# A change to a kernel

A Trainium2 kernel in Tile for eight cores. Each change is traced through the code before it is run; then its result is given, and at the end why.

## The inputs

From the reference program:

~~~python
D_MODEL = 2048
BATCH = 1
SEQ = 512
DEPTH = 1
CHUNK = 64
HEAD_DIM = 128
N_HEADS_SB = 8
N_HEADS_FOX = 8
W_SB = N_HEADS_SB * HEAD_DIM
W_FOX = N_HEADS_FOX * HEAD_DIM
MIX_WIDTH = W_SB + W_FOX
IN_COLS = 3 * W_SB + 3 * W_FOX + N_HEADS_FOX
D_FF = 4 * D_MODEL
Q_BLOCK = 128
EPS = 1e-6
kernel_name = "hybrid_stickbreaking_fox_block"
_drawn_inputs = setup_float32
def setup_float32(seed: int = 0) -> dict:
    key = jax.random.key(0)
    ks = jax.random.split(key, 12)
    f32 = jnp.float32
    x = jax.random.normal(ks[0], (BATCH, SEQ, D_MODEL), f32)
    g_attn = 1.0 + 0.05 * jax.random.normal(ks[1], (DEPTH, D_MODEL), f32)
    w_in = jax.random.normal(ks[2], (DEPTH, D_MODEL, IN_COLS), f32) * D_MODEL ** -0.5
    b_f = jax.random.uniform(ks[3], (DEPTH, N_HEADS_FOX), f32, 1.0, 4.0)
    g_out_sb = 1.0 + 0.05 * jax.random.normal(ks[4], (DEPTH, W_SB), f32)
    g_out_fox = 1.0 + 0.05 * jax.random.normal(ks[5], (DEPTH, W_FOX), f32)
    w_out = jax.random.normal(ks[6], (DEPTH, MIX_WIDTH, D_MODEL), f32) * MIX_WIDTH ** -0.5
    g_mlp = 1.0 + 0.05 * jax.random.normal(ks[7], (DEPTH, D_MODEL), f32)
    w_up = jax.random.normal(ks[8], (DEPTH, D_MODEL, D_FF), f32) * D_MODEL ** -0.5
    w_down = jax.random.normal(ks[9], (DEPTH, D_FF, D_MODEL), f32) * D_FF ** -0.5
    g_final = 1.0 + 0.05 * jax.random.normal(ks[10], (D_MODEL,), f32)
    return {"x": x, "g_attn": g_attn, "w_in": w_in, "b_f": b_f,
            "g_out_sb": g_out_sb, "g_out_fox": g_out_fox, "w_out": w_out,
            "g_mlp": g_mlp, "w_up": w_up, "w_down": w_down, "g_final": g_final}
def setup_float32(seed=0):
    import zlib
    import numpy as np
    out = dict(_drawn_inputs(seed))
    spreads = {}
    factors = {}
    for name, (base, spread) in spreads.items():
        noise = np.random.default_rng([zlib.crc32(name.encode()), seed]).standard_normal(out[name].shape)
        drawn = base * np.exp(spread * noise) if base else spread * noise
        out[name] = __import__('jax').numpy.asarray(drawn.astype(out[name].dtype))
    for name, factor in factors.items():
        out[name] = (out[name] * factor).astype(out[name].dtype)
    return out
def setup_inputs():
    return {k: jnp.asarray(v).astype(jnp.bfloat16) for k, v in setup_float32(0).items()}
~~~

## The kernel

This version passes the check below.

~~~python
import numpy as np
from concourse import mybir, bass
BF = mybir.dt.bfloat16
F32 = mybir.dt.float32
ACT = mybir.ActivationFunctionType
OP = mybir.AluOpType
AX = mybir.AxisListType
EPS = 1e-6
SCALE = 128 ** -0.5
BIG = -1.0e30
def input_shard_spec():
    a = ("core_a", "core_b", "hbm")
    return {"w_up": (None, None, a), "w_down": (None, a, None)}
def kernel(tc, ins, outs):
    nc = tc.nc
    x, w_in, w_out = ins["x"], ins["w_in"], ins["w_out"]
    w_up, w_down = ins["w_up"], ins["w_down"]
    out = outs[0]
    G8 = [list(range(8))]
    sp_pid = nc.sync.partition_id()
    tab = np.zeros((128, 16), np.float32)
    for p in range(128):
        tab[p, p % 16] = 1.0
    tab_d = nc.inline_tensor(tab)
    from contextlib import ExitStack
    es = ExitStack()
    with es:
        cp = es.enter_context(tc.sbuf_pool(name="cp", bufs=1))
        wp = es.enter_context(tc.sbuf_pool(name="wp", bufs=1))
        rp = es.enter_context(tc.sbuf_pool(name="rp", bufs=1))
        sp = es.enter_context(tc.sbuf_pool(name="sp", bufs=2))
        pp = es.enter_context(tc.psum_pool(name="pp", bufs=1))
        def ps(shape, dt=F32):
            return pp.tile(shape, dt, tag="mm", name="mm", bufs=2)
        def pz(shape, dt=F32):
            return pp.tile(shape, dt, tag="pz", name="pz", bufs=4)
        def pt_(shape, dt=F32):
            return pp.tile(shape, dt, tag="pt", name="pt", bufs=2)
        nc.scalar.preload_act_table_set("natural_log_exp_and_others")
        es.enter_context(tc.manual_schedule(engines={mybir.EngineType.PE, mybir.EngineType.DVE, mybir.EngineType.Activation, mybir.EngineType.SP}))
        early = tc.sbuf_pool(name="early", bufs=1)
        ep = early.__enter__()
        xr = cp.tile([128, 2048], BF, name="xr")
        nc.sync.dma_start(out=xr[0:64, :],
                          in_=x[0].rearrange("(b c t) d -> b c t d", b=4, c=8)[:, bass.ds(sp_pid, 1)]
                          .rearrange("b o t d -> b (o t) d"))
        xs0 = ep.tile([128, 16, 64], BF, name="xs0")
        def load_w(dst, col, n=128, parts=1, sel=None):
            st = 16 // parts
            for a in range(0, 16, st) if sel is None else (sel * st,):
                nc.sync.dma_start(
                    out=dst[:, a:a + st, :],
                    in_=w_in[0, a * 128:(a + st) * 128, bass.ds(sp_pid * n + col, n)]
                    .rearrange("(k p) c -> p k c", p=128))
        wq_s = ep.tile([128, 16, 128], BF, name="wq_s")
        wk_s = ep.tile([128, 16, 128], BF, name="wk_s")
        wq_f = ep.tile([128, 16, 128], BF, name="wq_f")
        wk_f = ep.tile([128, 16, 128], BF, name="wk_f")
        wvf = ep.tile([128, 16, 129], BF, name="wvf")
        wvs = ep.tile([128, 16, 128], BF, name="wvs")
        grow = cp.tile([50, 128], BF, name="grow")
        nc.scalar.dma_start(out=grow[0:16, :], in_=ins["g_attn"][0].rearrange("(k p) -> k p", p=128))
        nc.scalar.dma_start(out=grow[16:32, :], in_=ins["g_mlp"][0].rearrange("(k p) -> k p", p=128))
        nc.scalar.dma_start(out=grow[34:50, :], in_=ins["g_final"][:].rearrange("(k p) -> k p", p=128))
        load_w(wq_s[:], 0, parts=2)
        load_w(wk_s[:], 1024, parts=2, sel=0)
        tabs = cp.tile([128, 16], F32, name="tabs")
        bfr = cp.tile([128, 1], BF, name="bfr")
        wo = wp.tile([128, 2, 2048], BF, name="wo")
        wu = [wp.tile([128, 16, 256], BF, name=f"wu{c}") for c in range(4)]
        def loads_1():
            load_w(wk_s[:], 1024, parts=2, sel=1)
        def loads_2():
            load_w(wq_f[:], 3072)
            load_w(wvf[:, :, 0:128], 5120)
            nc.sync.dma_start(out=grow[32:33, :], in_=ins["g_out_sb"][0:1, bass.ds(sp_pid * 128, 128)])
            nc.sync.dma_start(out=grow[33:34, :], in_=ins["g_out_fox"][0:1, bass.ds(sp_pid * 128, 128)])
            load_w(wvf[:, :, 128:129], 6144, 1)
            nc.sync.dma_start(out=bfr[:], in_=ins["b_f"][0, bass.ds(sp_pid, 1)].partition_broadcast(128))
            load_w(wk_f[:], 4096)
            load_w(wvs[:], 2048)
            nc.sync.dma_start(out=tabs[:], in_=tab_d[:])
            nc.sync.dma_start(out=wo[:, 0, :], in_=w_out[0, bass.ds(sp_pid * 128, 128), :])
            nc.sync.dma_start(out=wo[:, 1, :], in_=w_out[0, bass.ds(sp_pid * 128 + 1024, 128), :])
            for c in range(4):
                nc.sync.dma_start(out=wu[c][:], in_=w_up[0, :, c * 256:(c + 1) * 256].rearrange("(k p) c -> p k c", p=128))
        wz = cp.tile([128, 512], BF, name="wz")
        nc.vector.memset(wz[:], 0.0)
        nc.vector.memset(xr[64:128, :], 0.0)
        g = nc.gpsimd
        ones = cp.tile([128, 128], BF, name="ones")
        g.memset(ones[:], 1.0)
        ident = cp.tile([128, 128], BF, name="ident")
        g.affine_select(out=ident[:], in_=ones[:], pattern=[[-1, 128]], compare_op=OP.is_equal,
                        fill=0.0, base=0, channel_multiplier=1)
        onesf = cp.tile([128, 128], F32, name="onesf")
        g.memset(onesf[:], 1.0)
        identf = cp.tile([128, 128], F32, name="identf")
        g.affine_select(out=identf[:], in_=onesf[:], pattern=[[-1, 128]], compare_op=OP.is_equal,
                        fill=0.0, base=0, channel_multiplier=1)
        epsb = cp.tile([128, 1], F32, name="epsb")
        g.memset(epsb[:], EPS)
        zer = cp.tile([128, 512], BF, name="zer")
        g.memset(zer[:], 0.0)
        nones = cp.tile([128, 128], BF, name="nones")
        g.memset(nones[:], -1.0)
        ntx = cp.tile([128, 128], BF, name="ntx")
        g.affine_select(out=ntx[:], in_=nones[:], pattern=[[1, 128]], compare_op=OP.is_ge,
                        fill=0.0, base=0, channel_multiplier=-1)
        mq = cp.tile([128, 128], BF, name="mq")
        g.affine_select(out=mq[:], in_=zer[:, 0:128], pattern=[[-1, 128]], compare_op=OP.is_ge,
                        fill=BIG, base=0, channel_multiplier=1)
        negm = cp.tile([128, 2, 256], BF, name="negm")
        g.affine_select(out=negm[:], in_=zer[:].rearrange("p (a b) -> p a b", a=2), pattern=[[-128, 2], [1, 256]],
                        compare_op=OP.is_gt, fill=BIG, base=0, channel_multiplier=-1)
        ntri = cp.tile([128, 128], BF, name="ntri")
        g.affine_select(out=ntri[:], in_=nones[:], pattern=[[-1, 128]], compare_op=OP.is_ge,
                        fill=0.0, base=0, channel_multiplier=1)
        rsel = cp.tile([128, 2, 128], BF, name="rsel")
        for b in range(2):
            g.memset(rsel[:, b, :], 0.0)
            for r in range(b, 4, 2):
                g.affine_select(out=rsel[:, b, :], in_=rsel[:, b, :], pattern=[[0, 128]], compare_op=OP.not_equal,
                                fill=1.0, base=-r, channel_multiplier=1)
        tmask = cp.tile([128, 16], F32, name="tmask")
        g.affine_select(out=tmask[:], in_=onesf[:, 0:16], pattern=[[-8, 16]], compare_op=OP.is_ge,
                        fill=0.0, base=0, channel_multiplier=1)
        g.affine_select(out=tmask[:], in_=tmask[:], pattern=[[8, 16]], compare_op=OP.is_ge,
                        fill=0.0, base=7, channel_multiplier=-1)
        bf32 = cp.tile([128, 1], F32, name="bf32")
        esel = cp.tile([128, 16], BF, name="esel")
        def warm(n, w=512):
            if n:
                p = pt_([128, 512])
                for _ in range(n):
                    nc.tensor.matmul(p[:, 0:w], lhsT=wz[:, 0:128], rhs=wz[:, 0:w], start=True, stop=True)
        warm(7)
        gT = cp.tile([128, 16], F32, name="gT")
        gp = pt_([128, 64], BF)
        nc.tensor.transpose(gp[:, 0:16], grow[0:16, :], ident[0:16, 0:16])
        nc.vector.tensor_copy(gT[:], gp[:, 0:16])
        hh = [rp.tile([128, 2, 8, 16, 16], BF, name=f"hh{h}") for h in range(2)]
        xrT = cp.tile([128, 16, 64], BF, name="xrT")
        def hview(pc):
            return hh[pc // 2][:, pc % 2].rearrange("p r a c -> p r (a c)")
        def hT(k, b0, b1):
            v = hview(k // 4).rearrange("p r (k b t) -> p k b r t", k=4, b=4)[:, k % 4]
            return v[:, b0] if b1 == b0 + 1 else v[:, b0:b1]
        hC = ep.tile([128, 16, 4, 128], BF, name="hC")
        def relayout(pc):
            nc.vector.tensor_copy(
                hC[:, pc * 4:pc * 4 + 4].rearrange("p k b (r t) -> p (k b) r t", r=8),
                hview(pc).rearrange("p r (kb t) -> p kb r t", t=16))
        def norm_x(cc):
            sq = ep.tile([128, 16, 64], BF, name="xsq")
            tmp = ep.tile([128, 16, 64], F32, name="xtmp")
            tp = []
            for a in range(4):
                p = pz([128, 8, 64])
                for k in range(8):
                    kk = (a % 2) * 8 + k
                    nc.tensor.matmul(p[:, k, :], lhsT=xr[:, kk * 128:(kk + 1) * 128], rhs=ident[:, 0:64],
                                     start=(k == 0), stop=True, skip_group_check=True)
                w = slice((a % 2) * 8, (a % 2) * 8 + 8)
                if a < 2:
                    nc.scalar.activation(sq[:, w, :], p[:], ACT.Square)
                else:
                    nc.vector.tensor_tensor(out=tmp[:, w, :], in0=p[:],
                                            in1=gT[:, w].unsqueeze(2).to_broadcast([128, 8, 64]), op=OP.mult)
                    tp.append(p)
            pss = pt_([128, 64])
            for k in range(16):
                nc.tensor.matmul(pss[:], lhsT=ones[:], rhs=sq[:, k, :], start=(k == 0), stop=(k == 15))
            rl = ep.tile([128, 64], F32, name="rl")
            nc.scalar.activation(rl[:], pss[:], ACT.Ln, bias=epsb[:], scale=1.0 / 2048)
            rb = ep.tile([128, 64], F32, name="rb")
            nc.scalar.activation(rb[:], rl[:], ACT.Exp, scale=-0.5)
            for pc in range(4):
                w = slice(pc * 4, pc * 4 + 4)
                nc.vector.tensor_tensor(out=xs0[:, w, :], in0=tmp[:, w, :],
                                        in1=rb[:].unsqueeze(1).to_broadcast([128, 4, 64]), op=OP.mult)
                inc = cc.remote_dma_broadcast_einops(hview(pc), xs0[:, w, :].rearrange("p k f -> p (k f)"),
                                                     remote_sem=cc.sems[8 + pc], repeat="R p f -> S p R f")
                cc.wait_inc(cc.sems[8 + pc], inc, acquire=[hview(pc)])
                if pc == 1:
                    nc.vector.tensor_copy(wk_s[0:1, 8, 0:1], xs0[0:1, 7, 0:1])
                    loads_1()
            nc.vector.tensor_copy(wq_f[0:1, 0, 0:1], xs0[0:1, 15, 0:1])
            loads_2()
            for a in range(2):
                nc.scalar.activation(xrT[:, a * 8:(a + 1) * 8, :], tp[a][:], ACT.Copy)
        gT2 = cp.tile([128, 34], F32, name="gT2")
        def gains2():
            gp2 = pt_([128, 64], BF)
            nc.tensor.transpose(gp2[:, 0:50], grow[:, :], ident[0:50, 0:50])
            nc.vector.tensor_copy(gT2[:], gp2[:, 16:50])
        qs = cp.tile([128, 512], BF, name="qs")
        ks = cp.tile([128, 512], BF, name="ks")
        qf = cp.tile([128, 512], BF, name="qf")
        kf = cp.tile([128, 512], BF, name="kf")
        vs = [cp.tile([128, 128], BF, name=f"vs{i}") for i in range(4)]
        vf = [cp.tile([128, 128], BF, name=f"vf{i}") for i in range(4)]
        fl = [cp.tile([128, 2], F32, name=f"fl{h}") for h in range(2)]
        def qkv_pair():
            pq, pk = ps([128, 512]), ps([128, 512])
            for pc in range(4):
                for p, w in ((pq, wq_s), (pk, wk_s)):
                    for k in range(pc * 4, pc * 4 + 4):
                        nc.tensor.matmul(p[:], lhsT=w[:, k, :], rhs=hT(k, 0, 4), start=(k == 0), stop=(k == 15))
                relayout(pc)
            nc.vector.tensor_scalar(out=qs[:], in0=pq[:], scalar1=SCALE, scalar2=None, op0=OP.mult)
            nc.scalar.activation(ks[:], pk[:], ACT.Copy)
        def qkv_t(dst, w, h, sc, act=False):
            p = ps([128, 256])
            for k in range(16):
                nc.tensor.matmul(p[:], lhsT=w[:, k, :], rhs=hT(k, 2 * h, 2 * h + 2), start=(k == 0), stop=(k == 15))
            o = dst[:, h * 256:(h + 1) * 256]
            if sc:
                nc.vector.tensor_scalar(out=o, in0=p[:], scalar1=SCALE, scalar2=None, op0=OP.mult)
            elif act:
                nc.scalar.activation(o, p[:], ACT.Copy)
            else:
                nc.vector.tensor_copy(o, p[:])
        def qkv_v(i, fox_side):
            h, b = i // 2, i % 2
            n = 129 if fox_side else 128
            w = wvf if fox_side else wvs
            p = ps([128, n])
            for k in range(16):
                nc.tensor.matmul(p[:], lhsT=hC[:, k, i, :], rhs=w[:, k, :], start=(k == 0), stop=(k == 15))
            if fox_side:
                nc.scalar.activation(fl[h][:, b:b + 1], p[:, 128:129], ACT.Identity, bias=bf32[:])
                nc.scalar.activation(vf[i][:], p[:, 0:128], ACT.Copy)
            else:
                nc.vector.tensor_copy(vs[i][:], p[:])
        lfs = []
        crow = [cp.tile([128, 128], BF, name=f"crow{h}") for h in range(2)]
        chls = [cp.tile([128, 128], BF, name=f"chl{h}") for h in range(2)]
        for h in range(2):
            g.memset(chls[h][:], 0.0)
        def gates(h):
            ab = sp.tile([128, 2], F32, tag="g_ab", name="g_ab")
            nc.scalar.activation(ab[:], fl[h][:], ACT.Abs)
            e = sp.tile([128, 2], F32, tag="g_e", name="g_e")
            nc.scalar.activation(e[:], ab[:], ACT.Exp, scale=-1.0)
            l = sp.tile([128, 2], F32, tag="g_l", name="g_l")
            nc.scalar.activation(l[:], e[:], ACT.Ln, bias=1.0)
            yield
            lf = sp.tile([128, 2], F32, tag="g_lf", name="g_lf")
            nc.vector.scalar_tensor_tensor(out=lf[:], in0=fl[h][:], scalar=0.0, in1=l[:], op0=OP.min, op1=OP.subtract)
            hib = cp.tile([128, 2], BF, name=f"lfh{h}")
            nc.vector.tensor_copy(hib[:], lf[:])
            lob = cp.tile([128, 2], BF, name=f"lfl{h}")
            nc.vector.tensor_tensor(out=lob[:], in0=lf[:], in1=hib[:], op=OP.subtract)
            lfs.append((hib, lob))
            yield
            cps = pt_([128, 2])
            for b in range(2):
                i = 2 * h + b
                for j in range(i + 1):
                    for t in range(2):
                        nc.tensor.matmul(cps[:, b:b + 1], lhsT=(ntx if j == i else nones)[:],
                                         rhs=lfs[j // 2][t][:, j % 2:j % 2 + 1], start=(b == 0 and j == 0 and t == 0),
                                         stop=True, skip_group_check=True)
            chl = chls[h]
            nc.vector.tensor_copy(chl[:, 0:2], cps[:])
            nc.vector.tensor_tensor(out=chl[:, 2:4], in0=cps[:], in1=chl[:, 0:2], op=OP.subtract)
            yield
            tp = pt_([128, 128], BF)
            nc.tensor.transpose(tp[:], chl[:], ident[:])
            nc.vector.tensor_copy(crow[h][:], tp[:])
        mixT = cp.tile([128, 4, 2, 128], BF, name="mixT")
        def head_out(h, head, o, rs):
            ss = sp.tile([128, 2], F32, tag="hss", name="hss", bufs=3)
            for b in range(2):
                junk = sp.tile([128, 128], BF, tag="hj", name="hj")
                nc.scalar.activation(junk[:], o[:, b, :], ACT.Square, accum_out=ss[:, b:b + 1],
                                     **({} if rs is None else {"scale": rs[:, b:b + 1]}))
            lnv = sp.tile([128, 2], F32, tag="hln", name="hln", bufs=3)
            nc.scalar.activation(lnv[:], ss[:], ACT.Ln, bias=epsb[:], scale=1.0 / 128)
            r = sp.tile([128, 2], F32, tag="hr", name="hr", bufs=3)
            nc.scalar.activation(r[:], lnv[:], ACT.Exp, scale=-0.5)
            yield
            on = sp.tile([128, 2, 128], BF, tag="on", name="on", bufs=3)
            for b in range(2):
                if rs is None:
                    nc.vector.tensor_scalar(out=on[:, b, :], in0=o[:, b, :], scalar1=r[:, b:b + 1], scalar2=None,
                                            op0=OP.mult)
                else:
                    nc.vector.tensor_scalar(out=on[:, b, :], in0=o[:, b, :], scalar1=r[:, b:b + 1],
                                            scalar2=rs[:, b:b + 1], op0=OP.mult, op1=OP.mult)
            yield
            tp = pt_([128, 2, 128], BF)
            for b in range(2):
                nc.tensor.transpose(tp[:, b, :], on[:, b, :], ident[:])
            nc.vector.tensor_scalar(out=mixT[:, 2 * h:2 * h + 2, head, :], in0=tp[:],
                                    scalar1=gT2[:, 16 + head:17 + head], scalar2=None, op0=OP.mult)
        def sb(h):
            n2 = h + 1
            q = qs[:, h * 256:(h + 1) * 256]
            zp, hi, lo, abt = {}, {}, {}, {}
            for jp in reversed(range(n2)):
                z = pz([128, 2, 256])
                for jj in range(2):
                    j = 2 * jp + jj
                    w = slice(128 if j == 2 * h + 1 else 0, 256)
                    nc.tensor.matmul(z[:, jj, w], lhsT=ks[:, j * 128:(j + 1) * 128], rhs=q[:, w], start=(jj == 0),
                                     stop=True, skip_group_check=True)
                if jp == h:
                    nc.tensor.matmul(z[:, 0, 0:128], lhsT=ident[:], rhs=negm[:, 0, 0:128], start=False, stop=True,
                                     skip_group_check=True)
                    nc.tensor.matmul(z[:, 1, :], lhsT=ident[:], rhs=negm[:, 1, :], start=False, stop=True,
                                     skip_group_check=True)
                zp[jp] = z
            def chain(jp):
                ab = sp.tile([128, 2, 256], F32, tag="ab", name="ab")
                nc.scalar.activation(ab[:], zp[jp][:], ACT.Abs)
                nc.scalar.activation(ab[:], ab[:], ACT.Exp, scale=-1.0)
                nc.scalar.activation(ab[:], ab[:], ACT.Ln, bias=1.0)
                abt[jp] = ab
            def split(jp):
                s = sp.tile([128, 2, 256], F32, tag="spl", name="spl")
                nc.vector.scalar_tensor_tensor(out=s[:], in0=zp[jp][:], scalar=0.0, in1=abt[jp][:], op0=OP.max, op1=OP.add)
                th = sp.tile([128, 2, 256], BF, tag="sphi", name="sphi", bufs=3)
                nc.vector.tensor_copy(th[:], s[:])
                tl = sp.tile([128, 2, 256], BF, tag="splo", name="splo", bufs=3)
                nc.vector.tensor_tensor(out=tl[:], in0=s[:], in1=th[:], op=OP.subtract)
                hi[jp] = th
                lo[jp] = tl
            chain(h)
            yield
            if h:
                chain(0)
            yield
            split(h)
            yield
            if h:
                split(0)
            yield
            aT = {}
            for jp in reversed(range(n2)):
                z = zp[jp]
                for jj in range(2):
                    j = 2 * jp + jj
                    seq = [(jq, t) for jq in range(j, 2 * n2) for t in ((hi, lo) if jq == j else (hi,))]
                    for jq, t in seq:
                        w = slice(128 if jq == 2 * h + 1 else 0, 256)
                        nc.tensor.matmul(z[:, jj, w], lhsT=(ntri[:] if jq == j else nones[:]),
                                         rhs=t[jq // 2][:, jq % 2, w], start=False, stop=True,
                                         skip_group_check=True)
                a = sp.tile([128, 2, 256], BF, tag="aT", name="aT", bufs=3)
                nc.scalar.activation(a[:], z[:], ACT.Exp)
                aT[jp] = a
                if jp:
                    yield
            yield
            o = pt_([128, 2, 128])
            for b in range(2):
                i = 2 * h + b
                for j in range(i + 1):
                    nc.tensor.matmul(o[:, b, :], lhsT=aT[j // 2][:, j % 2, b * 128:(b + 1) * 128], rhs=vs[j][:],
                                     start=(b == 0 and j == 0), stop=True, skip_group_check=True)
            yield from head_out(h, 0, o, None)
        def fox(h):
            nm = sp.tile([128, 2], F32, tag="nm", name="nm")
            p = sp.tile([128, 2, 512], BF, tag="pf", name="pf")
            s = sp.tile([128, 2], F32, tag="psm", name="psm")
            zs = []
            z = None
            for b in range(2):
                i = 2 * h + b
                nk = (i + 1) * 128
                if b == 0 or h:
                    z = pz([128, 512])
                    off = 0
                else:
                    off = 128
                first = off == 0
                zz = z[:, off:off + nk]
                nc.tensor.matmul(zz, lhsT=qf[:, i * 128:(i + 1) * 128], rhs=kf[:, 0:nk], start=first, stop=True,
                                 skip_group_check=True)
                for j in range(i + 1):
                    nc.tensor.matmul(zz[:, j * 128:(j + 1) * 128], lhsT=rsel[:, j % 2, :], rhs=crow[j // 2][:],
                                     start=False, stop=True, skip_group_check=True)
                nc.tensor.matmul(zz[:, i * 128:nk], lhsT=ident[:], rhs=mq[:], start=False, stop=True,
                                 skip_group_check=True)
                zs.append(zz)
            for b in range(2):
                nc.vector.tensor_reduce(out=nm[:, b:b + 1], in_=zs[b], axis=AX.X, op=OP.max, negate=True)
            yield
            for b in range(2):
                nk = (2 * h + b + 1) * 128
                nc.scalar.activation(p[:, b, 0:nk], zs[b], ACT.Exp, bias=nm[:, b:b + 1], accum_out=s[:, b:b + 1])
            yield
            n = 4 * h + 3
            tp = (pz if h else pt_)([128, n, 128], BF)
            idx = [(b, j) for b in range(2) for j in range(2 * h + b + 1)]
            for m, (b, j) in enumerate(idx):
                nc.tensor.transpose(tp[:, m, :], p[:, b, j * 128:(j + 1) * 128], ident[:])
            pT = sp.tile([128, 7, 128], BF, tag="pT", name="pT")
            nc.vector.tensor_copy(pT[:, 0:n, :], tp[:])
            rs = sp.tile([128, 2], F32, tag="prs", name="prs")
            nc.vector.reciprocal(rs[:], s[:])
            yield
            o = (pz if h else pt_)([128, 2, 128])
            for m, (b, j) in enumerate(idx):
                nc.tensor.matmul(o[:, b, :], lhsT=pT[:, m, :], rhs=vf[j][:], start=(m == 0), stop=True,
                                 skip_group_check=True)
            yield from head_out(h, 1, o, rs)
        def fin_gen(gn):
            for _ in gn:
                pass
        rcv = [rp.tile([128, 2048], BF, name=f"rcv{b}") for b in range(4)]
        wT = [cp.tile([128, 16, 16], F32, name=f"wT{b}") for b in range(4)]
        ev2 = [cp.tile([128, 1], F32, name=f"ev2_{b}") for b in range(4)]
        def a2a(cc, sem, dst, src):
            inc = cc.remote_dma_broadcast_einops(dst[:], src[:], remote_sem=sem, rearrange="R (S t) f -> S (R t) f")
            cc.wait_inc(sem, inc, acquire=[dst[:]])
        def outproj(i, hook=None, act=(0, 2)):
            pt = sp.tile([128, 2048], BF, tag="part", name="part", bufs=2)
            for c in range(4):
                p = (ps, pz)[c % 2]([128, 512])
                for hd in range(2):
                    nc.tensor.matmul(p[:], lhsT=mixT[:, i, hd, :], rhs=wo[:, hd, c * 512:(c + 1) * 512],
                                     start=(hd == 0), stop=(hd == 1))
                if c in act:
                    nc.scalar.activation(pt[:, c * 512:(c + 1) * 512], p[:], ACT.Copy)
                else:
                    nc.vector.tensor_copy(pt[:, c * 512:(c + 1) * 512], p[:])
                if hook is not None and c in hook:
                    hook[c]()
            return pt
        def send(cc, i, pt):
            a2a(cc, cc.sems[i], rcv[i], pt)
        w3 = []
        def colsum(sq):
            part = sp.tile([128, 16], F32, tag="cs", name="cs")
            nc.vector.tensor_reduce(out=part[:], in_=sq[:].rearrange("p k t -> p t k"), axis=AX.X, op=OP.add)
            return part
        def pick(gs):
            jk = sp.tile([128, 16], F32, tag="pj", name="pj")
            t = sp.tile([128, 1], F32, tag="pk", name="pk")
            nc.vector.tensor_tensor_reduce(out=jk[:], in0=gs, in1=tmask[:], scale=1.0, scalar=0.0, op0=OP.mult,
                                           op1=OP.add, accum_out=t[:])
            return t
        def bk(t):
            return t.unsqueeze(1).to_broadcast([128, 16, 16])
        def bt(t):
            return t.unsqueeze(2).to_broadcast([128, 16, 16])
        def mid(cc, i):
            h, b = i // 2, i % 2
            y = pz([128, 16, 16])
            if i == 1:
                for k in range(16):
                    nc.tensor.matmul(y[:, k, :], lhsT=xr[:, k * 128:(k + 1) * 128], rhs=ident[:, i * 16:(i + 1) * 16],
                                     start=(k == 0), stop=True, skip_group_check=True)
                yield
            for k in range(16):
                nc.tensor.matmul(y[:, k, :], lhsT=rcv[i][:, k * 128:(k + 1) * 128], rhs=esel[:],
                                 start=(k == 0 and i != 1), stop=True, skip_group_check=True)
            x1 = y if i == 1 else wT[i]
            if i != 1:
                nc.vector.tensor_tensor(out=wT[i][:], in0=y[:], in1=xrT[:, :, i * 16:(i + 1) * 16], op=OP.add)
            xs = sp.tile([128, 16, 16], BF, tag="xs", name="xs")
            nc.vector.tensor_tensor(out=xs[:], in0=x1[:], in1=bt(gT2[:, 0:16]), op=OP.mult)
            inc = cc.remote_dma_broadcast_einops(hh[h][:, b].rearrange("p r k t -> p r (k t)"),
                                                 xs[:].rearrange("p k t -> p (k t)"),
                                                 remote_sem=cc.sems[4 + i], repeat="R p f -> S p R f")
            cc.wait_inc(cc.sems[4 + i], inc, acquire=[hh[h][:, b].rearrange("p r k t -> p r (k t)")])
            sq = sp.tile([128, 16, 16], F32, tag="sqf", name="sqf")
            nc.scalar.activation(sq[:], x1[:], ACT.Square)
            yield
            cs = colsum(sq)
            yield
            gs = pt_([128, 16])
            nc.tensor.matmul(gs[:], lhsT=onesf[:], rhs=cs[:], start=True, stop=True)
            v = sp.tile([128, 16], F32, tag="v2", name="v2")
            nc.vector.tensor_scalar(out=v[:], in0=gs[:], scalar1=1.0 / 2048, scalar2=EPS, op0=OP.mult, op1=OP.add)
            nc.vector.tensor_tensor(out=wT[i][:], in0=x1[:], in1=bk(v[:]), op=OP.mult)
            vp = pick(v[:])
            nc.vector.scalar_tensor_tensor(out=ev2[i][:], in0=vp[:], scalar=EPS, in1=vp[:], op0=OP.mult, op1=OP.mult)
            if i == 3:
                for t in range(2):
                    w3.append(lp.tile([128, 16, 16], BF, name=f"w3_{t}"))
                nc.vector.tensor_copy(w3[0][:], wT[3][:])
                nc.vector.tensor_tensor(out=w3[1][:], in0=wT[3][:], in1=w3[0][:], op=OP.subtract)
        def up(h, u):
            for f in range(8):
                p = ps([128, 256])
                for k in range(16):
                    nc.tensor.matmul(p[:], lhsT=wu[f // 2][:, k, (f % 2) * 128:(f % 2 + 1) * 128],
                                     rhs=hh[h][:, :, :, k, :], start=(k == 0), stop=(k == 15))
                r = sp.tile([128, 256], BF, tag="ur", name="ur", bufs=3)
                nc.scalar.activation(r[:], p[:], ACT.Relu)
                t = lp.tile([128, 256], BF, tag="u", name="u", bufs=12)
                nc.vector.tensor_tensor(out=t[:], in0=r[:], in1=r[:], op=OP.mult)
                u.append(t)
                yield
        def down(cc, i, u, rcv2):
            b = i % 2
            pt = sp.tile([128, 2048], BF, tag="part", name="part", bufs=2)
            for c in range(4):
                p = ps([128, 512])
                for f in range(8):
                    nc.tensor.matmul(p[:], lhsT=u[f][:, b * 128:(b + 1) * 128], rhs=wd[c][:, f, :],
                                     start=(f == 0), stop=(f == 7))
                if c % 2 == 0:
                    nc.scalar.activation(pt[:, c * 512:(c + 1) * 512], p[:], ACT.Copy)
                else:
                    nc.vector.tensor_copy(pt[:, c * 512:(c + 1) * 512], p[:])
            a2a(cc, cc.sems[i], rcv2[i], pt)
        def down_last(cc, i, u, rcv2, hook):
            b = i % 2
            pt = sp.tile([128, 2048], BF, tag="part", name="part", bufs=2)
            def a2a_part(lo, hi, sem):
                inc = cc.remote_dma_broadcast_einops(rcv2[i][:, lo:hi], pt[:, lo:hi], remote_sem=sem,
                                                     rearrange="R (S t) f -> S (R t) f")
                cc.wait_inc(sem, inc, acquire=[rcv2[i][:, lo:hi]])
            for c in range(8):
                p = ps([128, 256])
                w = slice(c * 256, (c + 1) * 256)
                for f in range(8):
                    nc.tensor.matmul(p[:], lhsT=u[f][:, b * 128:(b + 1) * 128],
                                     rhs=wd[c // 2][:, f, (c % 2) * 256:(c % 2 + 1) * 256],
                                     start=(f == 0), stop=(f == 7))
                    if f == 3 and c + 0.5 in hook:
                        hook[c + 0.5]()
                if c % 2:
                    nc.scalar.activation(pt[:, w], p[:], ACT.Copy)
                else:
                    nc.vector.tensor_copy(pt[:, w], p[:])
                if c == 5:
                    a2a_part(0, 1536, cc.sems[8])
                if c == 7:
                    a2a_part(1536, 2048, cc.sems[i])
                if c in hook:
                    hook[c]()
        def out_dma(eng, i, fin, a=0, b=128):
            eng.dma_start(
                out=out[0, i * 128:(i + 1) * 128, :].rearrange("(r t) (c d) -> t c r d", r=8, c=8)[a // 8:b // 8],
                in_=fin[i][a:b])
        def final(cc, i, rcv2, fin, ks=((0, 16),)):
            single = len(ks) == 1
            sq = sp.tile([128, 16, 16], F32, tag="sqf", name="sqf")
            sg = lp.tile([128, 2, 16, 8], BF, tag="sg", name="sg", bufs=2)
            sgv = sg[:].rearrange("p a t c -> p c a t")
            ys = [pz([128, k1 - k0, 16]) for k0, k1 in ks]
            if single:
                src = [lp.tile([128, 16, 16], F32, tag="xo", name="xo", bufs=2)]
            else:
                src = ys
                for (k0, k1), y in zip(ks, ys):
                    for t in range(2):
                        nc.tensor.matmul(y[:], lhsT=ident[:], rhs=w3[t][:, k0:k1], start=(t == 0), stop=True,
                                         skip_group_check=True)
                yield
            gs = None if single else pt_([128, 16])
            if not single:
                sqb = lp.tile([128, 16, 16], BF, tag="sqb", name="sqb", bufs=1)
            for n, (k0, k1) in enumerate(ks):
                y = ys[n]
                for k in range(k0, k1):
                    nc.tensor.matmul(y[:, k - k0, :], lhsT=rcv2[i][:, k * 128:(k + 1) * 128], rhs=esel[:],
                                     start=(k == 0 and single), stop=True, skip_group_check=True)
                w = slice(k0, k1)
                if single:
                    nc.vector.tensor_tensor(out=src[0][:], in0=y[:], in1=wT[i][:], op=OP.add)
                    nc.scalar.activation(sq[:], src[0][:], ACT.Square)
                else:
                    nc.scalar.activation(sqb[:, w], y[:], ACT.Square)
                    if n == 0:
                        out_dma(nc.scalar, 2, fin)
                nc.vector.tensor_tensor(out=sgv[:, k0 // 2:k1 // 2], in0=src[n][:].rearrange("p (c a) t -> p c a t", a=2),
                                        in1=gT2[:, 18 + k0:18 + k1].rearrange("p (c a) -> p c a", a=2).unsqueeze(3)
                                        .to_broadcast([128, (k1 - k0) // 2, 2, 16]), op=OP.mult)
                if k1 < 16:
                    yield
            if not single:
                for k in range(16):
                    nc.tensor.matmul(gs[:], lhsT=ones[:], rhs=sqb[:, k, :],
                                     start=(k == 0), stop=(k == 15))
            else:
                cs = colsum(sq)
                yield
                gs = pt_([128, 16])
                nc.tensor.matmul(gs[:], lhsT=onesf[:], rhs=cs[:], start=True, stop=True)
            ms = pick(gs[:])
            lnv = sp.tile([128, 1], F32, tag="lnv", name="lnv", bufs=4)
            nc.scalar.activation(lnv[:], ms[:], ACT.Ln, bias=ev2[i][:], scale=1.0 / 2048)
            r = sp.tile([128, 1], F32, tag="rstd", name="rstd", bufs=4)
            nc.scalar.activation(r[:], lnv[:], ACT.Exp, scale=-0.5)
            tp = pt_([128, 2, 128], BF)
            for a in range(2):
                nc.tensor.transpose(tp[:, a, :], sg[:, a, :, :].rearrange("p t c -> p (t c)"), ident[:])
            fo = sp.tile([128, 2, 128], BF, tag="fo", name="fo")
            nc.vector.tensor_scalar(out=fo[:], in0=tp[:], scalar1=r[:], scalar2=None, op0=OP.mult)
            yield
            pieces = ((0, 128),) if single else ((0, 64), (64, 128))
            for n, (a, b) in enumerate(pieces):
                sem = cc.sems[4 + i] if n == 0 else cc.sems[9]
                inc = cc.remote_dma_broadcast_einops(fin[i][a:b], fo[a:b].rearrange("p a d -> p (a d)"),
                                                     remote_sem=sem, repeat="R p f -> S p R f")
                cc.wait_inc(sem, inc, acquire=[fin[i][a:b]])
                if i != 2:
                    out_dma(nc.sync, i, fin, a, b)
        with tc.collective(replica_groups=G8, shared_outs=[t[:] for t in rcv] + [t[:] for t in hh], sems=12) as cc:
            norm_x(cc)
            ga, gb = gates(0), gates(1)
            s0, s1 = sb(0), sb(1)
            f0, f1 = fox(0), fox(1)
            m0, m1, m2, m3 = [mid(cc, i) for i in range(4)]
            warm(6)
            qkv_pair()
            next(s0)
            next(s1)
            next(s0)
            qkv_t(qf, wq_f, 0, 1)
            next(s0)
            qkv_t(qf, wq_f, 1, 1)
            next(s0)
            nc.scalar.copy(bf32[:], bfr[:])
            next(s1)
            qkv_v(0, 1)
            qkv_v(1, 1)
            next(ga)
            next(s1)
            next(ga)
            next(s0)
            qkv_t(kf, wk_f, 0, 0, True)
            next(ga)
            next(s1)
            next(s1)
            fin_gen(ga)
            qkv_v(2, 1)
            next(f0)
            qkv_v(0, 0)
            next(f0)
            qkv_v(1, 0)
            next(f0)
            next(s0)
            qkv_v(3, 1)
            next(gb)
            next(f0)
            next(s1)
            next(s0)
            next(gb)
            gains2()
            qkv_t(kf, wk_f, 1, 0)
            next(f0)
            next(gb)
            fin_gen(s0)
            fin_gen(f0)
            nc.scalar.copy(esel[:], tabs[:])
            qkv_v(2, 0)
            fin_gen(gb)
            next(f1)
            p0 = outproj(0, {1: lambda: next(f1)})
            send(cc, 0, p0)
            qkv_v(3, 0)
            next(f1)
            next(s1)
            p1 = outproj(1, {0: lambda: next(f1), 1: lambda: next(s1)}, (0, 2, 3))
            send(cc, 1, p1)
            next(f1)
            fin_gen(s1)
            fin_gen(f1)
            next(m0)
            p2 = outproj(2, {1: lambda: (next(m1), next(m1))})
            send(cc, 2, p2)
            next(m0)
            p3 = outproj(3)
            send(cc, 3, p3)
            next(m1)
            early.__exit__(None, None, None)
            lp = es.enter_context(tc.sbuf_pool(name="lp", bufs=1))
            wd = [lp.tile([128, 8, 512], BF, name=f"wd{c}") for c in range(4)]
            fin = [lp.tile([128, 8, 256], BF, name=f"fin{b}") for b in range(4)]
            u0 = []
            g0 = up(0, u0)
            next(g0)
            fin_gen(m0)
            fin_gen(m1)
            next(m2)
            next(g0)
            next(m2)
            next(m3)
            next(g0)
            fin_gen(m2)
            next(m3)
            for c in range(4):
                nc.vector.tensor_copy(wd[c][0:1, 0, 0:1], ident[0:1, 0:1])
            for c in range(4):
                nc.sync.dma_start(out=wd[c][:], in_=w_down[0, :, c * 512:(c + 1) * 512].rearrange("(k p) c -> p k c", p=128))
            next(g0)
            fin_gen(m3)
            fin_gen(g0)
        rcv2 = rcv
        with tc.collective(replica_groups=G8, shared_outs=[t[:] for t in rcv2] + [t[:] for t in fin], sems=10) as cc:
            down(cc, 0, u0, rcv2)
            down(cc, 1, u0, rcv2)
            u1 = []
            g1 = up(1, u1)
            e0, e1, e2 = [final(cc, i, rcv2, fin) for i in range(3)]
            e3 = final(cc, 3, rcv2, fin, ((0, 12), (12, 16)))
            next(g1)
            next(e0)
            next(g1)
            next(e0)
            next(e1)
            next(g1)
            fin_gen(e0)
            next(e1)
            next(g1)
            fin_gen(e1)
            fin_gen(g1)
            down(cc, 2, u1, rcv2)
            down_last(cc, 3, u1, rcv2, {2: lambda: next(e2), 4.5: lambda: next(e2), 4: lambda: fin_gen(e2)})
            next(e3)
            next(e3)
            next(e3)
            fin_gen(e3)
~~~

## The check

Each version is built for the chip and then run in the instruction-level simulator with its race detector on. The run must end, and the outputs must be finite and agree with the reference within bounds. A version can fail by a data race, a semaphore race, a deadlock, NaN or inf, wrong values, a read of memory that it has not written, or a refusal by the build. The simulator fills memory that was never written with NaN and refuses most reads of bytes that still belong to an earlier tile. Tile gives a tile its slot at its first write; tiles of one tag take their slots in the order in which the code first writes them, while other ready work may be reordered; a deadlock over slots is found when the kernel is built.

## Change 1, to the kernel above

~~~diff
--- before.py
+++ after.py
@@ -331,14 +331,14 @@
             yield
             if h:
                 chain(0)
-            yield
+                yield
             split(h)
-            yield
-            if h:
-                split(0)
             yield
             aT = {}
             for jp in reversed(range(n2)):
+                if jp < h:
+                    split(jp)
+                    yield
                 z = zp[jp]
                 for jj in range(2):
                     j = 2 * jp + jj
@@ -613,11 +613,9 @@
             qkv_pair()
             next(s0)
             next(s1)
-            next(s0)
             qkv_t(qf, wq_f, 0, 1)
             next(s0)
             qkv_t(qf, wq_f, 1, 1)
-            next(s0)
             nc.scalar.copy(bf32[:], bfr[:])
             next(s1)
             qkv_v(0, 1)
@@ -629,39 +627,39 @@
             qkv_t(kf, wk_f, 0, 0, True)
             next(ga)
             next(s1)
-            next(s1)
             fin_gen(ga)
             qkv_v(2, 1)
             next(f0)
-            qkv_v(0, 0)
-            next(f0)
-            qkv_v(1, 0)
-            next(f0)
-            next(s0)
+            next(s1)
             qkv_v(3, 1)
             next(gb)
             next(f0)
+            next(gb)
+            qkv_v(0, 0)
+            next(f0)
+            next(gb)
+            qkv_v(1, 0)
+            next(s0)
+            next(f0)
+            fin_gen(gb)
             next(s1)
             next(s0)
-            next(gb)
+            next(f0)
+            qkv_t(kf, wk_f, 1, 0, True)
             gains2()
-            qkv_t(kf, wk_f, 1, 0)
-            next(f0)
-            next(gb)
             fin_gen(s0)
             fin_gen(f0)
+            next(f1)
             nc.scalar.copy(esel[:], tabs[:])
             qkv_v(2, 0)
-            fin_gen(gb)
-            next(f1)
             p0 = outproj(0, {1: lambda: next(f1)})
             send(cc, 0, p0)
+            next(f1)
             qkv_v(3, 0)
+            next(s1)
             next(f1)
-            next(s1)
-            p1 = outproj(1, {0: lambda: next(f1), 1: lambda: next(s1)}, (0, 2, 3))
+            p1 = outproj(1, {1: lambda: next(s1), 2: lambda: next(f1)}, (0, 2, 3))
             send(cc, 1, p1)
-            next(f1)
             fin_gen(s1)
             fin_gen(f1)
             next(m0)
~~~

### Trace

1. The hunks in order.
 - `sb`, first part: the second `yield` moves under `if h:`, and `if h: split(0)` with its `yield` goes. Touches tags `ab`, `spl`, `sphi`, `splo`.
 - `sb`, jp loop: `if jp < h: split(jp); yield` is added. Touches `hi`, `lo` and the z banks of tag `pz`.
 - Driver, top: two `next(s0)` are removed around the `qf` projections.
 - Driver, after `kf` half 0: one `next(s1)` is removed.
 - Driver, middle: `qkv_v(0,0)`, `qkv_v(1,0)`, the steps of `f0`, `s0`, `s1`, `gb` and `fin_gen(gb)` are re-ordered; `kf` half 1 is copied by ScalarE. Touches tags `mm`, `pz`, `pt`, and tiles `vs`, `vf`, `crow`, `kf`.
 - Driver, tail: `next(f1)` steps move around `esel`, `qkv_v(2,0)`, `qkv_v(3,0)` and the two `outproj` calls. Touches tags `pz`, `pt`, `mm`.

2. Yields of the new `sb`. For h=0: step 1 makes z and `chain(0)`; step 2 `split(0)`; step 3 the ntri matmuls and Exp into `aT`; step 4 `o = pt_([128, 2, 128])` plus the Square/Ln/Exp of `head_out`; step 5 `on`; the finish does the transpose. For h=1: step 1 z and `chain(1)`; 2 `chain(0)`; 3 `split(1)`; 4 the jp=1 matmuls and Exp; 5 `split(0)`; 6 the jp=0 matmuls and Exp; 7 `o`; 8 `on`; then the finish.

3. Does jp=1 of h=1 need the halves of jp=0 before `split(0)`? Its j is 2 or 3, and `range(j, 2 * n2)` ends at 3, so `jq // 2` is 1. Only `hi[1]` and `lo[1]` are read. For jp=0, `split(0)` is step 5 and the matmuls are step 6. No missing key; this closes.

4. Driver steps written out: s0[1], s1[1], qf half 0, s0[2], qf half 1, bf32, s1[2], qkv_v(0,1), qkv_v(1,1), ga[1], s1[3], ga[2], s0[3], kf half 0, ga[3], s1[4], `fin_gen(ga)`, qkv_v(2,1), f0[1], s1[5], qkv_v(3,1), gb[1], f0[2], gb[2], qkv_v(0,0), f0[3], gb[3], qkv_v(1,0), s0[4], f0[4], `fin_gen(gb)`, s1[6], s0[5], f0[5], kf half 1, `gains2`, and the two finishes.

5. Data before reads. s0[4] reads vs[0] and vs[1], both copied just before. f0[4] reads vf[0] and vf[1], written before ga[1]. gb[1] reads `fl[1]`, whose two columns come from qkv_v(2,1) and qkv_v(3,1). f0[1] reads crow[0], written by `fin_gen(ga)`. f1[1] reads all of kf and crow[1], both already emitted. s1[7] reads vs[2] and vs[3], after qkv_v(3,0). All these are in place.

6. SBUF tags. `ab` has 2 slots: s0's is last read in s0[2], and the third tile is first written in s1[2], so it fits. `sphi`, `splo` and `aT` each have 3 slots and 3 tiles here. `spl` has 2: s0's `s` is finished in s0[2], before the third in s1[5]. These close.

7. Tag `pz`, 4 slots. After `norm_x` come the s0 z, the s1 z for jp=1, the s1 z for jp=0, then f0's z. s0's z is released by the Exp of s0[3], and jp=1's by s1[4]. f1's two z follow s1[6], which releases jp=0's. In `outproj(0)`, c=1 takes another and the hook's f1[2] frees f1's pair. f1's transposes and then its `o` follow, and in `outproj(1)` the hook at c=2 frees `o`. At most four are live; no stall.

8. Tag `pt`, `bufs=2`. What holds slots around `fin_gen(gb)`? ga[3] takes `cps`, freed by the two `chl` DVE instructions. `fin_gen(ga)` takes `tp`, freed by its `crow[0]` copy. f0[3] takes `tp`, since h=0 selects `pt_`; it is freed by the `pT` copy in the same step. gb[3] takes `cps`, freed by its own `chl` writes. At this point no `pt` tile remains to be read by a later driver step.

9. Then s0[4] writes `o = pt_([128, 2, 128])`. ScalarE's Square reads it in that step, but the last reader is in s0[5]: `nc.vector.tensor_scalar(out=on[:, b, :], in0=o[:, b, :], ...)`. f0[4] writes `o = (pz if h else pt_)([128, 2, 128])`, a `pt` tile for h=0, whose last reader is the `on` pair of f0[5]. Both slots are now held.

10. `fin_gen(gb)` runs between f0[4] and s0[5]. It executes `tp = pt_([128, 128], BF)`, `nc.tensor.transpose(tp[:], chl[:], ident[:])`, `nc.vector.tensor_copy(crow[h][:], tp[:])`. This is a third `pt` tile with both slots occupied. Its transpose must wait until one `o` is released.

11. Can either `o` be released first? s0's needs the `on` instructions of s0[5], f0's those of f0[5]. Both are VectorE instructions written after the `crow[1]` copy. `tc.manual_schedule(engines={... PE, ... DVE, ... Activation, ... SP})` names PE and DVE, so their instructions keep code order. The Trainium skill's page on PSUM states that the VectorE queue is strict FIFO, so `on` cannot pass the copy once queued behind it.

12. The cycle is: transpose into `tp` waits for a slot; the slot waits for `on` on VectorE; `on` sits behind the `crow[1]` copy; the copy waits for the transpose. Could another release break it? The `cps` and earlier `tp` slots are the very ones the two `o` tiles took, and `o` in `sb` is not touched by any release before s0[5]. Nothing breaks it.

13. Does the version before the change avoid this for a stated reason? There `next(s0)` (the `on` step) precedes `next(gb)` and `gains2()`, and f0's `on` precedes the `next(gb)` that writes `cps`. Never more than two `pt` tiles are live at once. The count agrees with `bufs=2` there, and reaches three only in the new order.

14. Remaining places, briefly. `gains2` comes after f0[5], when both `o` are free. s1[7] takes one `pt`, and f1's z, its transposes of `p` and its `o` use `pz`. `qkv_t(kf, wk_f, 1, 0, True)` is a PSUM to SBUF ScalarE Copy, a legal form. The sends and semaphores keep their order: `send(cc, 0, p0)` then `send(cc, 1, p1)`.

15. Weighing: the only fault found is the third `pt` tile in `fin_gen(gb)`, with s0's and f0's `o` both awaiting later VectorE reads. It does not depend on timing, because PE and DVE orders are fixed by the manual schedule. A slot cycle of this kind is found when the kernel is built, before any value is computed. The forecast is a deadlock.

Verdict before the run: it deadlocks (chance of passing: 4 in 100).

### Result

The version deadlocked.

~~~text
concourse.bass_interp.DeadlockException: Deadlock detected!
Tile pt_711 (needed by I-712, InstMatmult from kernel.py::270) is waiting for a slot of tag 'pt' (without tag= or offset=, a tile's tag is its name) of pool 'pp' (bufs=2); all of that tag's slots are held by pt_685, pt_698.
If the tiles on a line above must be live at the same time, raise bufs= for their tag or give some of them another tag.
Core 0, ins I-713, InstTensorCopy from kernel.py::271 deadlocked waiting for instruction I-712, InstMatmult from kernel.py::270 to complete in instruction I-713
Core 0, ins I-714, InstMatmult from kernel.py::348 deadlocked waiting for instruction I-712, InstMatmult from kernel.py::270 to start in instruction I-714
Core 0, ins I-715, InstMatmult from kernel.py::348 deadlocked waiting for instruction I-714, InstMatmult from kernel.py::348 to start in instruction I-715
Core 0, ins I-716, InstMatmult from kernel.py::348 deadlocked waiting for instruction I-715, InstMatmult from kernel.py::348 to start in instruction I-716
Core 0, ins I-720, InstMatmult from kernel.py::348 deadlocked waiting for instruction I-717, InstMatmult from kernels/tile
~~~

## Trying a fix

Steps 9 to 12 found this fault: `pt_711`, needed by the transpose I-712, is the `tp` of `fin_gen(gb)`; `pt_685` and `pt_698` are the `o` tiles of s0[4] and f0[4], and I-713 is the `crow[1]` copy. `fin_gen(gb)` has to precede both `o` tiles.

~~~diff
--- before.py
+++ after.py
@@ -640,7 +640,7 @@
             next(gb)
             qkv_v(1, 0)
+            fin_gen(gb)
             next(s0)
             next(f0)
-            fin_gen(gb)
             next(s1)
             next(s0)
~~~

Before s0[4], the `tp` of f0[3] is released by its `pT` copy and the `cps` of gb[3] by the two `chl` writes, so the transpose gets a slot. Its own copy frees it again, and then only the two `o` tiles are live until their `on` steps. The moved step needs only `chl`, already written, and f1[1] still comes later. Tags `pz` and `mm` recount within 4 and 2; the risk left is a hidden fault elsewhere in the new order. Chance of passing: 93 in 100.

The patched version passed the check.

The run confirms that the moved line clears the slot cycle, and no second fault shows; the patched version was not run on a chip. The patch cures the fault for the check and keeps the change. It gives up having the `crow[1]` transpose queued behind both `o` tiles' matmuls. "has to precede both `o` tiles" is false: after f0[5], beside `gains2()`, would also do, since both `on` pairs are then written, and so would a place between s0[4] and f0[4], since one free slot is enough.

## Why change 1 failed

The rule that decides is the `bufs=2` of `pt_` together with `tc.manual_schedule`, which names PE and DVE: a slot is held until its tile's last read or write, and a third tile cannot wait for a reader that is written behind its own copy on the same engine. Before the change, `fin_gen(gb)` came after the `on` steps of both heads, so its `tp` never met two `o` tiles that were still to be read.

On a chip. The build stops while the instructions are being ordered, so no program exists and nothing reaches a chip.

The trace in hindsight. Steps 9 to 12 decided it, by the right cause.

Step 13 is right that the old order kept to two: `fin_gen(f0)` and `fin_gen(s0)` came after both `on` steps, the `next(gb)` that writes `cps` and `fin_gen(gb)` after f0's `on`, and `gains2()` after s0's.

Step 12 is right that the two `o` tiles took the slots of the earlier `cps` and `tp`: the `pt` tile just before s0's `o` is gb's `cps`, and the one before that f0's `tp`. With only two slots, ga's tiles had used the same ones earlier.

The result settles that no other release breaks the cycle. The patched version, which differs only in the place of `fin_gen(gb)`, passed, so the rest of the new order holds as steps 5 to 7 and 14 found.

To carry over. When steps of interleaved generators are re-ordered under a manual schedule, count the live tiles of each tag at every step, holding each tile until its last read or write in program order, and check that a new tile's slot is not freed only by instructions queued behind that tile's own writer or reader on the same engine, or by instructions that wait for ones so queued.
